# A change to a kernel

A Trainium2 kernel in Tile. Each change is traced through the code before it is run; then its result is given, and at the end why.

## The inputs

From the reference program:

~~~python
D_MODEL = 2048
BATCH = 1
SEQ = 256
DEPTH = 1
HEAD_DIM = 128
N_ATTN_HEADS = 8
ATTN_W = N_ATTN_HEADS * HEAD_DIM
DILATED_PATTERNS = ((128, 1), (512, 4), (2048, 16))
BAND_BLOCK = 128
N_GLA_HEADS = 4
GLA_DK = 128
GLA_DV = 256
GLA_KW = N_GLA_HEADS * GLA_DK
GLA_VW = N_GLA_HEADS * GLA_DV
GLA_GATE_RANK = 16
GLA_TAU = 16.0
GLA_CHUNK = 64
MIX_COLS = 3 * ATTN_W + 2 * GLA_KW + 2 * GLA_VW + GLA_GATE_RANK
N_MEM = 256
N_XATTN_HEADS = 4
XATTN_W = N_XATTN_HEADS * HEAD_DIM
D_FF = 5632
ROPE_THETA = 10000.0
EPS = 1e-6
NEG = -1e30
kernel_name = "hybrid_dilated_gla_macaron_layer"
_drawn_inputs = setup_inputs
def setup_inputs(seed: int = 0) -> dict:
    key = jax.random.key(seed)
    ks = iter(jax.random.split(key, 32))
    L = DEPTH
    def w(shape, fan_in):
        return jax.random.normal(next(ks), shape, jnp.float32) * (fan_in ** -0.5)
    def gain(shape):
        return 1.0 + 0.02 * jax.random.normal(next(ks), shape, jnp.float32)
    return {
        "x": jax.random.normal(next(ks), (BATCH, SEQ, D_MODEL), jnp.float32),
        "mem": jax.random.normal(next(ks), (BATCH, N_MEM, D_MODEL), jnp.float32),
        "ffn1_norm": gain((L, D_MODEL)),
        "ffn1_w_gate": w((L, D_MODEL, D_FF), D_MODEL),
        "ffn1_w_up": w((L, D_MODEL, D_FF), D_MODEL),
        "ffn1_w_down": w((L, D_FF, D_MODEL), D_FF),
        "mix_norm": gain((L, D_MODEL)),
        "w_in": w((L, D_MODEL, MIX_COLS), D_MODEL),
        "attn_q_norm": gain((L, HEAD_DIM)),
        "attn_k_norm": gain((L, HEAD_DIM)),
        "gla_w_gate2": w((L, GLA_GATE_RANK, GLA_KW), GLA_GATE_RANK),
        "gla_b_gate2": 0.01 * jax.random.normal(next(ks), (L, GLA_KW), jnp.float32),
        "gla_out_norm": gain((L, GLA_DV)),
        "w_out": w((L, ATTN_W + GLA_VW, D_MODEL), ATTN_W + GLA_VW),
        "xattn_norm": gain((L, D_MODEL)),
        "mem_norm": gain((L, D_MODEL)),
        "xattn_w_q": w((L, D_MODEL, XATTN_W), D_MODEL),
        "xattn_w_k": w((L, D_MODEL, XATTN_W), D_MODEL),
        "xattn_w_v": w((L, D_MODEL, XATTN_W), D_MODEL),
        "xattn_q_norm": gain((L, HEAD_DIM)),
        "xattn_k_norm": gain((L, HEAD_DIM)),
        "xattn_w_o": w((L, XATTN_W, D_MODEL), XATTN_W),
        "ffn2_norm": gain((L, D_MODEL)),
        "ffn2_w_gate": w((L, D_MODEL, D_FF), D_MODEL),
        "ffn2_w_up": w((L, D_MODEL, D_FF), D_MODEL),
        "ffn2_w_down": w((L, D_FF, D_MODEL), D_FF),
    }
def setup_inputs(seed=0):
    import zlib
    import numpy as np
    out = dict(_drawn_inputs(seed))
    spreads = {}
    factors = {'ffn1_norm': 5.372,
     'mix_norm': 3.38,
     'attn_q_norm': 8.0,
     'attn_k_norm': 8.0,
     'gla_b_gate2': 8.0,
     'gla_out_norm': 7.755,
     'xattn_norm': 8.0,
     'mem_norm': 8.0,
     'xattn_q_norm': 8.0,
     'xattn_k_norm': 8.0,
     'ffn2_norm': 7.815}
    for name, (base, spread) in spreads.items():
        noise = np.random.default_rng([zlib.crc32(name.encode()), seed]).standard_normal(out[name].shape)
        drawn = base * np.exp(spread * noise) if base else spread * noise
        out[name] = __import__('jax').numpy.asarray(drawn.astype(out[name].dtype))
    for name, factor in factors.items():
        out[name] = (out[name] * factor).astype(out[name].dtype)
    return out
~~~

## The kernel

This version passes the check below.

~~~python
from contextlib import ExitStack
import concourse.bass as bass
import concourse.tile as tile
from concourse import mybir
from concourse.masks import make_identity
from concourse._compat import with_exitstack
F32 = mybir.dt.float32
F32R = mybir.dt.float32r
U32 = mybir.dt.uint32
AF = mybir.ActivationFunctionType
ALU = mybir.AluOpType
AX = mybir.AxisListType
PSUM = bass.MemoryType.PSUM
P = 128
S = 256
TT = S // P
D = 2048
NC = D // 512
FF = 5632
NF = FF // 512
EPS = 1e-6
NEG = 1e30
HD = 128
CH = 64
WPRI = 200
WARM = 10
WB = 4
G0 = 2
MEM0 = 1
MEMC = 2
MEMS = 3
PR0 = 2
PR1 = 17
VA = 17
XK = 7
MEML = 3
SCD = 1
SCI = 1
ROPE = 8
XPRI = 170
UB = 20
MRAW = 2
MB = 16
SB = 6
WRAW = 3
FRAW = 3
FWB = 3
PARTS = ((0, 1, 2, 3), (4, 5, 6, 7), (8, 9, 10))
@with_exitstack
def layer_kernel(ctx: ExitStack, tc: tile.TileContext, A: dict, out: bass.AP):
    nc = tc.nc
    V, SC, G, PE, SY = nc.vector, nc.scalar, nc.gpsimd, nc.tensor, nc.sync
    con = ctx.enter_context(tc.tile_pool(name="con", bufs=1))
    wp = ctx.enter_context(tc.tile_pool(name="wp", bufs=1))
    sp = ctx.enter_context(tc.tile_pool(name="sp", bufs=SB))
    st = ctx.enter_context(tc.tile_pool(name="st", bufs=16))
    pa = ctx.enter_context(tc.tile_pool(name="pa", bufs=4, space=PSUM))
    pm = ctx.enter_context(tc.tile_pool(name="pm", bufs=4, space=PSUM))
    phase = {}
    places = list(range(WRAW))
    def open_phase(name, half_step):
        phase.update(half_step=half_step, pool=tc.alloc_tile_pool(name=name, bufs=1, reuse_waits="tile"))
        for tag in ("wh", "wl"):
            if half_step:
                FT(tag, FWB, [P, 4, 512], F32R, tag)
            else:
                FT(tag, WB, [P, 2, 512], F32R, tag)
        if half_step:
            phase["side"] = phase["pool"]
            for i in range(WRAW, WRAW + FRAW):
                FT(f"raw{i}", 1, [P, 4, 512], F32, "raw")
                places.append(i)
            FT("h", 8, [P, 4, S], F32, "h")
    def open_side(name):
        phase["side"] = tc.alloc_tile_pool(name=name, bufs=1, reuse_waits="tile")
    def close_side():
        phase["side"].release()
        places[:] = [i for i in places if i < WRAW]
    def raw_tile(place, shape):
        pool = wp if place < WRAW else phase["side"]
        return pool.tile(shape, F32, tag=f"raw{place}", name="raw", bufs=1)
    def close_phase():
        places[:] = [i for i in places if i < WRAW]
        phase["pool"].release()
    def U(shape, dt, name):
        return phase["pool"].tile(shape, dt, tag="u", name=name, bufs=UB)
    def FT(tag, bufs, shape, dt, name):
        return phase["pool"].tile(shape, dt, tag=tag, name=name, bufs=bufs)
    def W2(shape, name, dt=F32):
        return sp.tile(shape, dt, tag="w", name=name)
    def ST(n, name):
        return st.tile([P, n], F32, tag="st", name=name)
    def PM(shape, name):
        return pm.tile(shape, F32, tag="ps", name=name)
    pend = []
    def later(n, fn):
        pend.append([n, fn])
    def tick():
        due = []
        for e in pend:
            e[0] -= 1
            if e[0] <= 0:
                due.append(e)
        for e in due:
            pend.remove(e)
            e[1]()
    issued = {}
    def in_turn(key, ins):
        if key in issued:
            tc.add_manual_dep(ins.ins, issued[key], mybir.DependencyInfo(
                mybir.DependencyClass.NoSync, mybir.DependencyReason.DATA), reason="weights in turn")
        issued[key] = ins.ins.name
    gain = con.tile([P, 82], F32, name="gain")
    xload, wload = [], []
    open_phase("half1", True)
    with tc.high_priority(100000):
        SY.dma_start(gain, A["gains"])
        for i, (W, g) in enumerate((("gate", 0), ("up", 0), ("gate", 1))):
            raw = raw_tile(i, [P, 4, 512])
            wload.append(raw)
            step = 2 if i else 1
            if i != 1:
                xr = FT("h", 8, [P, 4, S], F32, "xr")
                xload.append(xr)
            for k in range(0, 4, step):
                if i != 1:
                    SY.dma_start(xr[:, k:k + step], A["xT"][g, :, k:k + step])
                SY.dma_start(raw[:, k:k + step], A[f"ffn1_w_{W}"][0, g, :, k:k + step])
    xs = [con.tile([P, TT, 512], F32, name=f"x{c}") for c in range(NC)]
    def load(W, c, g):
        place = places.pop(0)
        if wload:
            return wload.pop(0), place
        with tc.high_priority(WPRI):
            raw = raw_tile(place, list(W.shape[-3:]))
            in_turn("load", SY.dma_start(raw, W[c, g]))
        return raw, place
    def split(wh, wl, src):
        return SC.copy(wh, src), V.tensor_sub(wl, src, wh.bitcast(F32))
    def wsplit(wh, wl, src):
        for key, ins in zip(("cast", "sub"), split(wh, wl, src)):
            in_turn(key, ins)
    def wgroup(W, c, g, fine=None, step=None):
        raw, place = load(W, c, g)
        places.append(place)
        n = W.shape[-1]
        kn = W.shape[-2]
        whole = phase["half_step"]
        m = kn if whole else kn // 2
        for h in range(1 if whole else 2):
            with tc.high_priority(WPRI):
                wh, wl = (FT(x, FWB if whole else WB, [P, m, n], F32R, x) for x in ("wh", "wl"))
                for i in range(0, m, step or m):
                    d = slice(i, i + (step or m))
                    if fine:
                        fine(m * h + i)
                    wsplit(wh[:, d], wl[:, d], raw[:, m * h + d.start:m * h + d.stop])
            ks = [(kn * g + m * h + kk, wh[:, kk], wl[:, kk]) for kk in range(m)]
            for i in range(0, m, kn // 2):
                yield ks[i:i + kn // 2]
    def mm3(acc, lhs, half, first, last, ts=range(TT), seeded=False):
        for t in ts:
            for i, (k, wh, wl) in enumerate(half):
                lh, ll = lhs(k, t)
                PE.matmul(acc[t], lh, wh, start=first and i == 0, stop=False, skip_group_check=seeded)
                PE.matmul(acc[t], lh, wl, start=False, stop=False, skip_group_check=seeded)
                PE.matmul(acc[t], ll, wh, start=False, stop=last and i == len(half) - 1, skip_group_check=seeded)
    def whole(acc, lhs, group, last):
        for i, j in ((0, 0), (1, 0), (0, 1)):
            for t in range(TT):
                for n, w in enumerate(group):
                    PE.matmul(acc[t], lhs(w[0], t)[i], w[1 + j], start=False,
                              stop=last and j == 1 and n == len(group) - 1, skip_group_check=True)
            if i or j:
                tick()
    def new_sums():
        return tuple(phase["side"].tile([P, 2, 4, S], F32R, tag=n, name=n, bufs=1) for n in ("sh", "sl"))
    def sums_of(ga, gb):
        t0, t1 = slice(0, P), slice(P, S)
        sums = new_sums()
        if phase["half_step"]:
            fa, fb = (FT("h", 8, [P, 4, S], F32, n) for n in ("fa", "fb"))
        else:
            fa, fb = (raw_tile(i, [P, 4, S]) for i in (WRAW, WRAW + 1))
        for f, (h, l) in ((fa, ga), (fb, gb)):
            V.tensor_add(f, h.bitcast(F32), l.bitcast(F32))
        V.tensor_sub(fb[:, :, t1], fa[:, :, t1], fb[:, :, t1])
        V.tensor_sub(fa[:, :, t1], fa[:, :, t0], fa[:, :, t1])
        V.tensor_sub(fa[:, :, t0], fb[:, :, t1], fa[:, :, t0])
        V.tensor_add(fb[:, :, t0], fb[:, :, t0], fa[:, :, t0])
        for i, f in enumerate((fa, fb)):
            split(*(x[:, i] for x in sums), f)
        return sums
    def product(acc, lhs, w, start):
        first = start
        for i, j in ((0, 0), (1, 0), (0, 1)):
            for k in range(4):
                PE.matmul(acc, lhs(k)[i], w[k][j], start=first, stop=j == 1 and k == 3, skip_group_check=not start)
                first = False
        tick()
    def strassen(Wl, cl, Wr, cr, lhs, ab, sums, groups, mid=None, last=False):
        a, b = ab
        (ral, pal), (rar, par) = load(Wl, cl, a), load(Wr, cr, a)
        (rbr, pbr), (rbl, pbl) = load(Wr, cr, b), load(Wl, cl, b)
        places.extend((pbl, par, pbr))
        def parts(src):
            large = phase["half_step"]
            m, w = 4 if large else 2, []
            for k in range(0, 4, m):
                with tc.high_priority(WPRI):
                    wh, wl = (FT(x, FWB if large else WB, [P, m, 512], F32R, x) for x in ("wh", "wl"))
                    wsplit(wh, wl, src[:, k:k + m])
                w += [(wh[:, i], wl[:, i]) for i in range(m)]
            return w
        def add(dst, x, y):
            with tc.high_priority(WPRI):
                V.tensor_add(dst, x, y)
        def accumulate(dst, x):
            with tc.high_priority(WPRI):
                G.dma_start(dst, x, accum_op=ALU.add)
        def of(g, t):
            return lambda k: lhs(4 * g + k, t)
        def s_(i):
            g, t = ((1, 1), (0, 0), (0, 1), (1, 0))[i]
            return lambda k: tuple(x[:, g, k, t * P:(t + 1) * P] for x in sums)
        x, y = PM([P, 512], "x"), PM([P, 512], "y")
        c0l, c0r, c1r = (pa.tile([P, 512], F32, tag="acc", name="acc") for _ in range(3))
        product(x, of(a, 0), parts(ral), True)
        with tc.high_priority(WPRI):
            SC.copy(c0l, x)
        add(ral, ral, rar)
        accumulate(rar, rbr)
        product(y, s_(0), parts(ral), True)
        with tc.high_priority(WPRI):
            ys = W2([P, 512], "ys")
            SC.copy(ys, y)
        add(ral, ral, rbr)
        product(x, s_(1), parts(ral), False)
        with tc.high_priority(WPRI):
            V.tensor_sub(c0r, ys, x)
        product(c0l, of(b, 0), parts(rbl), False)
        accumulate(ral, rbl)
        product(x, s_(2), parts(rar), False)
        with tc.high_priority(WPRI):
            V.tensor_sub(c1r, ys, x)
        product(c0r, s_(3), parts(rbr), False)
        if mid:
            mid()
        accs = ((c0l, x), (c0r, c1r))
        for i, g in enumerate(groups):
            end = i == len(groups) - 1
            for j, (acc, W, c) in enumerate(zip(accs, (Wl, Wr), (cl, cr))):
                if last and end and j:
                    both = [w for half in wgroup(W, c, g) for w in half]
                    for t in range(TT):
                        mm3(acc, lhs, both, False, True, (t,), seeded=True)
                    break
                both = [w for half in wgroup(W, c, g) for w in half]
                whole(acc, lhs, both, end)
                if i == j == 0:
                    places.append(pal)
                    product(x, of(b, 1), parts(ral), False)
        return accs
    def proj(W, c, lhs, groups):
        n = W.shape[-1]
        acc = [pa.tile([P, n], F32, tag="acc", name="acc") for _ in range(TT)]
        groups = list(groups)
        for i, g in enumerate(groups):
            for h, half in enumerate(wgroup(W, c, g)):
                mm3(acc, lhs, half, i == 0 and h == 0, i == len(groups) - 1 and h == 1)
                tick()
        return acc
    def plain_pair(Wl, cl, Wr, cr, lhs, groups, fine=None):
        accs = tuple(tuple(pa.tile([P, 512], F32, tag="acc", name="acc") for _ in range(TT)) for _ in range(2))
        for i, g in enumerate(groups):
            for acc, W, c in zip(accs, (Wl, Wr), (cl, cr)):
                own = fine if i == 0 and acc is accs[0] else None
                for h, half in enumerate(wgroup(W, c, g, own, 1 if own else 2)):
                    mm3(acc, lhs, half, i == 0 and h == 0, i == len(groups) - 1 and h == 1)
                    tick()
                if fine and acc is accs[0] and g < NC - 1:
                    fine(4 * g + 4)
        return accs
    def split_from_psum(hi, lo, ps):
        SC.copy(hi, ps)
        V.tensor_sub(lo, ps, hi.bitcast(F32))
    xT = {}
    def xtiles(c):
        hi = con.tile([P, 4, S], F32R, name=f"xTh{c}", tag=f"xTh{c}")
        lo = con.tile([P, 4, S], F32R, name=f"xTl{c}", tag=f"xTl{c}")
        xT[c] = (hi, lo)
        return hi, lo
    def packed_load(src, k0, n):
        xr = U([P, n, S], F32, "xr")
        SY.dma_start(xr, src[k0 // 4, :, k0 % 4:k0 % 4 + n])
        return xr
    def packed(xr, k0, n, hi, lo, g0):
        if n == 1:
            SC.activation(xr[:, 0], xr[:, 0], AF.Copy, scale=gain[:, g0 + k0:g0 + k0 + 1])
        else:
            G.tensor_tensor(xr, xr, gain[:, g0 + k0:g0 + k0 + n].unsqueeze(2).broadcast_to([P, n, S]), op=ALU.mult)
        SC.copy(hi, xr)
        V.tensor_sub(lo, xr, hi.bitcast(F32))
    def sumsq(c, src, ss):
        for t in range(TT):
            junk = W2([P, 512], "junk")
            SC.activation(junk, src[:, t], AF.Square, accum_out=ss[:, t, c:c + 1])
    def norm_chunk(c, src, g0, ss):
        sumsq(c, src, ss)
        def turn():
            hi, lo = xtiles(c)
            for t in range(TT):
                tp = PM([P, 4, P], "tp")
                for j in range(4):
                    PE.transpose(tp[:, j], src[:, t, j * P:(j + 1) * P], ident)
                xg = W2([P, 4, P], "xg")
                V.tensor_tensor(xg, tp, gain[:, g0 + 4 * c:g0 + 4 * c + 4].unsqueeze(2).broadcast_to([P, 4, P]),
                                op=ALU.mult)
                sl = slice(t * P, (t + 1) * P)
                SC.copy(hi[:, :, sl], xg)
                V.tensor_sub(lo[:, :, sl], xg, hi[:, :, sl].bitcast(F32))
        later(1 + 2 * (c % 2), turn)
    def lhs_x(k, t):
        hi, lo = xT[k // 4]
        sl = slice(t * P, (t + 1) * P)
        return hi[:, k % 4, sl], lo[:, k % 4, sl]
    def rpow(dst, src):
        G.tensor_tensor(dst, src, mhalf[:, :src.shape[1]], op=ALU.pow)
    def rstd_of(ss, name):
        tot = ST(TT, name + "t")
        V.tensor_reduce(tot, ss, axis=AX.X, op=ALU.add)
        ms = ST(TT, name + "m")
        V.tensor_scalar(ms, tot, 1.0 / D, EPS, op0=ALU.mult, op1=ALU.add)
        r = con.tile([P, TT], F32, name=name)
        rpow(r, ms)
        return r
    def new_ss(name):
        return con.tile([P, TT, NC], F32, name=name)
    def ffn(pre, r, after, fine=None, last=False):
        wg, wu, wd = (A[f"{pre}_w_{n}"] for n in ("gate", "up", "down"))
        hT = {}
        def turn(f, hs):
            hi, lo = (FT("h", 8, [P, 4, S], F32R, n) for n in ("hTh", "hTl"))
            for t in range(TT):
                tp = PM([P, 4, P], "tp")
                for j in range(4):
                    PE.transpose(tp[:, j], hs[t][:, j * P:(j + 1) * P], ident)
                sl = slice(t * P, (t + 1) * P)
                with tc.high_priority(WPRI):
                    split_from_psum(hi[:, :, sl], lo[:, :, sl], tp)
            hT[f] = (hi, lo)
        def lhs_h(k, t):
            sl = slice(t * P, (t + 1) * P)
            return tuple(p[:, k % 4, sl] for p in hT[k // 4])
        sums = kept = None
        for part in PARTS:
            end = part is PARTS[-1]
            hsums = []
            def sums_h():
                with tc.high_priority(WPRI):
                    hsums.append(sums_of(hT[part[0]], hT[part[1]]))
            def sums_back():
                with tc.high_priority(WPRI):
                    hsums.append(new_sums())
                    for x, d in zip(hsums[-1], kept):
                        G.dma_start(x.bitcast(F32), d)
            for f in part:
                plain = sums is None
                if plain:
                    gate, upv = plain_pair(wg, f, wu, f, lhs_x, range(NC), fine)
                    with tc.high_priority(120):
                        sums = sums_of(xT[2], xT[3])
                    if callable(r):
                        r = r()
                else:
                    gate, upv = strassen(wg, f, wu, f, lhs_x, (2, 3), sums, (0, 1),
                                         mid=sums_h if f == part[-1] else None)
                sg, hs = [], []
                with tc.high_priority(WPRI):
                    for t in range(TT):
                        s = W2([P, 512], "sg")
                        SC.activation(s, gate[t], AF.Silu, scale=r[:, t:t + 1])
                        sg.append(s)
                    for t in range(TT):
                        h = W2([P, 512], "h")
                        V.scalar_tensor_tensor(h, upv[t], r[:, t:t + 1], sg[t], op0=ALU.mult, op1=ALU.mult)
                        hs.append(h)
                later(2, lambda f=f, hs=hs: turn(f, hs))
                if plain:
                    kept = [tc.dram_tile([P, 2, 4, S], F32, name=f"{pre}_{n}") for n in ("sh", "sl")]
                    for x, d in zip(sums, kept):
                        G.dma_start(d, x.bitcast(F32))
            for c in range(0, NC, 2):
                accs = strassen(wd, c, wd, c + 1, lhs_h, part[:2], hsums[0], part[2:],
                                mid=sums_back if c and not end else None, last=last and end and c == NC - 2)
                for d, acc in zip((c, c + 1), accs):
                    for t in range(TT):
                        V.scalar_tensor_tensor(xs[d][:, t], acc[t], 0.5, xs[d][:, t], op0=ALU.mult, op1=ALU.add)
                    if end:
                        after(d)
            sums = hsums[-1]
    def head_scale(acc, r, r2, t, scale_in, sign, name):
        sq = W2([P, 4, HD], "sq")
        SC.activation(sq, acc.rearrange("p (h d) -> p h d", d=HD), AF.Square)
        ss = ST(4, name + "s")
        V.tensor_reduce(ss, sq, axis=AX.X, op=ALU.add)
        ms = ST(4, name + "m")
        a, b = (1.0, HD * EPS) if scale_in else (1.0 / HD, EPS)
        V.tensor_scalar(ms, ss, r2[:, t:t + 1], None, op0=ALU.mult)
        V.tensor_scalar(ms, ms, a, b, op0=ALU.mult, op1=ALU.add)
        rs = ST(4, name + "r")
        rpow(rs, ms)
        f = ST(4, name + "f")
        V.tensor_scalar(f, rs, r[:, t:t + 1], sign, op0=ALU.mult, op1=ALU.mult)
        return f
    def squared(r, name):
        r2 = con.tile([P, TT], F32, name=name)
        V.tensor_mul(r2, r, r)
        return r2
    mhalf = con.tile([P, P], F32, name="mhalf")
    V.memset(mhalf, -0.5)
    warm = ST(1, "warm")
    SC.activation(warm, mhalf[:, 0:1], AF.Silu)
    wps = PM([P, P], "wps")
    for i in range(WARM):
        PE.matmul(wps, mhalf, mhalf, start=True, stop=True)
    ident = con.tile([P, P], F32, name="ident")
    make_identity(nc, ident)
    def first(k):
        if k < 4:
            if k == 0:
                xtiles(0)
            hi, lo = xT[0]
            packed(xload[0][:, k:k + 1], k, 1, hi[:, k:k + 1], lo[:, k:k + 1], 0)
            if k == 3:
                xload.pop(0)
        else:
            with tc.high_priority(WPRI):
                hi, lo = xtiles(k // 4)
                if xload:
                    xr = xload.pop(0)
                else:
                    xr = FT("h", 8, [P, 4, S], F32, "xr")
                    SY.dma_start(xr, A["xT"][k // 4])
                if k > 4:
                    for c in (k // 2 - 4, k // 2 - 3):
                        SY.dma_start(xs[c], A["x"][0, :, c * 512:(c + 1) * 512].rearrange("(t p) d -> p t d", p=P))
                for j in (0, 2):
                    packed(xr[:, j:j + 2], k + j, 2, hi[:, j:j + 2], lo[:, j:j + 2], 0)
    def load_x():
        ss1 = new_ss("ss1")
        for c in range(NC):
            with tc.high_priority(XPRI - 34 * c):
                sumsq(c, xs[c], ss1)
        return rstd_of(ss1, "r1")
    ss2 = new_ss("ss2")
    ffn("ffn1", load_x, lambda c: norm_chunk(c, xs[c], 16, ss2), fine=first)
    r2 = rstd_of(ss2, "r2")
    close_phase()
    open_phase("middle", False)
    win = A["w_in"]
    r2sq = squared(r2, "r2sq")
    rq = con.tile([P, TT], F32, name="rq")
    V.tensor_scalar(rq, r2, float(HD) ** -0.5, None, op0=ALU.mult)
    graw = U([P, 16, 16], F32, "graw")
    SY.dma_start(graw, A["w_rank"])
    ghl = U([P, 16, 32], F32R, "ghl")
    SC.copy(ghl[:, :, 0:16], graw)
    V.tensor_sub(ghl[:, :, 16:32], graw, ghl[:, :, 0:16].bitcast(F32))
    wg2 = U([33, 512], F32, "wg2")
    SY.dma_start(wg2, A["w_rank2"])
    glrT = U([33, S], F32, "glrT")
    G.memset(glrT[32:33, :], 1.0)
    keep = U([P, P], F32, "keep")
    G.memset(keep, 1.0)
    G.memset(keep.rearrange("p (c j) -> p c j", j=CH)[:, :, 0:1], 0.0)
    hm = con.tile([P, 2], F32, name="hm")
    G.memset(hm, 0.0)
    G.memset(hm[0:CH, 0:1], 1.0)
    G.memset(hm[CH:P, 1:2], 1.0)
    cm = U([P, P], U32, "cm")
    SY.dma_start(cm, A["c_chunk"])
    gon = U([P, 256], F32, "gon")
    SY.dma_start(gon, A["gla_out_norm"][0].partition_broadcast(P))
    cnt = U([P, 384], F32, "cnt")
    SY.dma_start(cnt, A["c_count"])
    off = U([P, 384], F32, "off")
    SY.dma_start(off, A["c_mask"])
    open_side("pairs")
    xsums = sums_of(xT[0], xT[1])
    places.extend(range(WRAW, WRAW + MRAW))
    def pair(c):
        return strassen(win, c, win, c + 1, lhs_x, (0, 1), xsums, (2, 3))
    def per_t(name):
        return [U([P, 4, P], F32, name) for _ in range(TT)]
    eb, enb, edec = per_t("eb"), per_t("enb"), per_t("edec")
    qeT, keT, kdT = per_t("qeT"), per_t("keT"), per_t("kdT")
    def gated(which, c):
        acc = proj(win, c, lhs_x, range(4))
        sc_ = []
        for t in range(TT):
            qs = U([P, 512], F32, "qs")
            SC.activation(qs, acc[t], AF.Copy, scale=(rq if which == "q" else r2)[:, t:t + 1])
            sc_.append(qs)
        def turn():
            for t in range(TT):
                tp = PM([P, 4, P], "tp")
                for j in range(4):
                    PE.transpose(tp[:, j], sc_[t][:, j * P:(j + 1) * P], ident)
                if which == "q":
                    V.tensor_mul(qeT[t], tp, eb[t])
                else:
                    V.tensor_mul(keT[t], tp, enb[t])
                    V.tensor_mul(kdT[t], tp, edec[t])
        return turn
    q_turn = gated("q", 6)
    r2b = con.tile([P, TT, 32], F32, name="r2b")
    V.tensor_copy(r2b, r2.unsqueeze(2).broadcast_to([P, TT, 32]))
    gps = PM([32, S], "gps")
    for k in range(16):
        hi, lo = xT[k // 4]
        PE.matmul(gps, ghl[:, k], hi[:, k % 4], start=(k == 0), stop=False)
        PE.matmul(gps, ghl[:, k], lo[:, k % 4], start=False, stop=(k == 15))
    rps = PM([32, S], "rps")
    for t in range(TT):
        PE.matmul(rps[:, t * P:(t + 1) * P], r2b[:, t], ident, start=True, stop=True)
    rrow = W2([32, S], "rrow")
    SC.copy(rrow, rps)
    V.tensor_mul(glrT[0:32, :], gps, rrow)
    def decays():
        zps, lzs = [], []
        for t in range(TT):
            zp = PM([P, 4, P], "zp")
            for h in range(4):
                PE.matmul(zp[:, h], wg2[:, h * P:(h + 1) * P], glrT[:, t * P:(t + 1) * P], start=True, stop=True)
            zps.append(zp)
        for t in range(TT):
            lz = U([P, 4, P], F32, "lz")
            SC.activation(lz, zps[t], AF.Abs)
            lzs.append(lz)
        for t in range(TT):
            SC.activation(lzs[t], lzs[t], AF.Exp, scale=-1.0)
        for t in range(TT):
            SC.activation(lzs[t], lzs[t], AF.Ln, bias=1.0)
        for t in range(TT):
            la = U([P, 4, P], F32, "la")
            V.scalar_tensor_tensor(la, zps[t], 0.0, lzs[t], op0=ALU.min, op1=ALU.subtract)
            cb = U([P, 4, P], F32, "cb")
            for h in range(4):
                V.tensor_tensor_scan(cb[:, h], keep, la[:, h], 0.0, op0=ALU.mult, op1=ALU.add)
            cb4 = cb.rearrange("p h (c j) -> p (h c) j", j=CH)
            bd = U([P, 8, CH], F32, "bd")
            V.tensor_tensor(bd, cb4[:, :, CH - 1:CH].broadcast_to([P, 8, CH]), cb4, op=ALU.subtract)
            SC.activation(eb[t], cb, AF.Exp, scale=1.0 / 16.0)
            SC.activation(enb[t], cb, AF.Exp, scale=-1.0 / 16.0)
            SC.activation(edec[t].rearrange("p h (c j) -> p (h c) j", j=CH), bd, AF.Exp, scale=1.0 / 16.0)
    later(1, decays)
    later(7, q_turn)
    k_turn = gated("k", 7)
    kd = []
    def kd_turn():
        for t in range(TT):
            tp = PM([P, 4, P], "tp")
            for j in range(4):
                PE.transpose(tp[:, j], kdT[t][:, j], ident)
            for c in range(2 if t == 0 else 1):
                k_ = U([P, 4, P], F32, "kd")
                SC.activation(k_, tp, AF.Copy, scale=hm[:, c:c + 1])
                kd.append(k_)
    at = per_t("at")
    for t in range(TT):
        G.memset(at[t], 0.0)
    def gated_scores():
        for t in range(TT):
            ap = PM([P, 4, P], "ap")
            for h in range(4):
                PE.matmul(ap[:, h], keT[t][:, h], qeT[t][:, h], start=True, stop=True)
            V.copy_predicated(at[t], cm.unsqueeze(1).broadcast_to([P, 4, P]), ap)
    later(1, k_turn)
    later(3, gated_scores)
    later(4, kd_turn)
    vg = [[U([P, 512], F32, "vg") for _ in range(TT)] for _ in range(2)]
    og = [[FT("og", 4, [P, 512], F32, "og") for _ in range(TT)] for _ in range(2)]
    sts = {}
    orr = {}
    def states(p2):
        for c in range(3):
            t, j = c // 2, c % 2
            dsp = PM([P, 2, 256], "dsp")
            for hh in range(2):
                PE.matmul(dsp[:, hh], kd[c][:, 2 * p2 + hh], vg[p2][t][:, hh * 256:hh * 256 + 256], start=True, stop=True)
            sh = U([P, 2, 256], F32, "sh")
            if c == 0:
                SC.copy(sh, dsp)
            else:
                for hh in range(2):
                    V.scalar_tensor_tensor(sh[:, hh], sts[p2, c - 1][:, hh],
                                           eb[t][:, 2 * p2 + hh, j * CH + CH - 1:j * CH + CH], dsp[:, hh],
                                           op0=ALU.mult, op1=ALU.add)
            sts[p2, c] = sh
    def outputs(p2):
        oss = ST(4, "oss")
        for t in range(TT):
            op = PM([P, 2, 256], "op")
            for hh in range(2):
                h = 2 * p2 + hh
                PE.matmul(op[:, hh], at[t][:, h], vg[p2][t][:, hh * 256:hh * 256 + 256], start=True, stop=True)
                for c in (2 * t, 2 * t + 1):
                    if c:
                        rows = slice((c % 2) * CH, (c % 2) * CH + CH)
                        PE.matmul(op[rows, hh], qeT[t][:, h, rows], sts[p2, c - 1][:, hh], start=False,
                                  stop=False, skip_group_check=True)
            SC.copy(og[p2][t], op.rearrange("p a b -> p (a b)"))
            for hh in range(2):
                junk = W2([P, 256], "junk")
                SC.activation(junk, og[p2][t][:, hh * 256:hh * 256 + 256], AF.Square,
                              accum_out=oss[:, 2 * t + hh:2 * t + hh + 1])
        om = ST(4, "om")
        V.tensor_scalar(om, oss, 1.0 / 256, EPS, op0=ALU.mult, op1=ALU.add)
        rr = con.tile([P, 4], F32, name=f"orr{p2}")
        rpow(rr, om)
        orr[p2] = rr
    for p2 in range(2):
        acc = proj(win, 8 + p2, lhs_x, range(4))
        for t in range(TT):
            SC.activation(vg[p2][t], acc[t], AF.Copy, scale=r2[:, t:t + 1])
        later(1, lambda p2=p2: states(p2))
        later(3, lambda p2=p2: outputs(p2))
    mT = {}
    def gate_turn(p2, o2s):
        for t in range(TT):
            hi = U([P, 4, P], F32R, "mTh")
            lo = U([P, 4, P], F32R, "mTl")
            tp = PM([P, 4, P], "tp")
            for j in range(4):
                PE.transpose(tp[:, j], o2s[t][:, j * P:(j + 1) * P], ident)
            split_from_psum(hi, lo, tp)
            mT[2 + p2, t] = (hi, lo)
    gb = W2([P, 4, HD], "gb")
    SY.dma_start(gb.rearrange("p a d -> p (a d)"), A["rope_gains"].partition_broadcast(P))
    tab = per_t("tab")
    for t in range(TT):
        SY.dma_start(tab[t], A["c_rope"][t * P:(t + 1) * P])
        G.tensor_tensor(tab[t], tab[t], gb, op=ALU.mult)
    T = {}
    pn = {}
    def roped(which, g, i, c):
        acc = proj(win, c, lhs_x, range(4))
        qns = []
        for t in range(TT):
            f = head_scale(acc[t], r2, r2sq, t, which == "q", 1.0, which)
            un = W2([P, 4, 2, 64], "un")
            for h in range(4):
                SC.activation(un[:, h].rearrange("p s d -> p (s d)"), acc[t][:, h * HD:(h + 1) * HD], AF.Copy,
                              scale=f[:, h:h + 1])
            a_ = tab[t][:, 2 * i].unsqueeze(1).broadcast_to([P, 4, HD])
            t1 = W2([P, 4, HD], "t1")
            G.tensor_tensor(t1, un.rearrange("p h s d -> p h (s d)"), a_, op=ALU.mult)
            t2 = W2([P, 4, 2, 64], "t2")
            for s in range(2):
                b_ = tab[t][:, 2 * i + 1, 64 * s:64 * s + 64].unsqueeze(1).broadcast_to([P, 4, 64])
                V.tensor_tensor(t2[:, :, s], un[:, :, 1 - s], b_, op=ALU.mult)
            qn = U([P, 4, HD], F32, "qn")
            V.tensor_add(qn, t1, t2.rearrange("p h s d -> p h (s d)"))
            qns.append(qn)
        def turn():
            for h0 in (0, 2):
                tp = PM([P, 2, TT, P], "tp")
                for j in range(2):
                    for t in range(TT):
                        PE.transpose(tp[:, j, t], qns[t][:, h0 + j], ident)
                dst = U([P, 2, S], F32, which + "T")
                SC.copy(dst, tp.rearrange("p a t d -> p a (t d)"))
                T[which, g, h0] = dst
        later(ROPE, turn)
    def scores(g, h0):
        qT, kT = T["q", g, h0], T["k", g, h0]
        for j in range(2):
            h = h0 + j
            sc = PM([P, 384], "sc")
            PE.matmul(sc[:, 0:128], qT[:, j, 0:128], kT[:, j, 0:128], start=True, stop=True)
            PE.matmul(sc[:, 128:384], qT[:, j, 128:256], kT[:, j, :], start=True, stop=True)
            s_ = W2([P, 384], "s_")
            mn = ST(2, "mn")
            den = ST(2, "den")
            p_ = W2([P, 384], "p_")
            pc = U([P, 384], F32, "pc")
            for t, sl in ((0, slice(0, 128)), (1, slice(128, 384))):
                V.tensor_tensor_reduce(s_[:, sl], sc[:, sl], off[:, sl], 1.0, 3e38, ALU.add, ALU.min, mn[:, t:t + 1])
                SC.activation(p_[:, sl], s_[:, sl], AF.Exp, bias=mn[:, t:t + 1], scale=-1.0)
                V.scalar_tensor_tensor(pc[:, sl], p_[:, sl], 1.0, cnt[:, sl], op0=ALU.mult, op1=ALU.mult,
                                       accum_out=den[:, t:t + 1])
            rd = ST(2, "rd")
            V.reciprocal(rd, den)
            for t, sl in ((0, slice(0, 128)), (1, slice(128, 384))):
                SC.activation(pc[:, sl], pc[:, sl], AF.Copy, scale=rd[:, t:t + 1])
            pn[g, h] = pc
    def probs_turn(g):
        for h in range(4):
            tp = PM([P, 3, P], "tp")
            for j in range(3):
                PE.transpose(tp[:, j], pn[g, h][:, j * P:(j + 1) * P], ident)
            pT = U([P, 3, P], F32, "pT")
            SC.copy(pT, tp)
            pn[g, h] = pT
    def attend(g, va):
        for h0 in (0, 2):
            hi = U([P, 2, S], F32R, "mTh")
            lo = U([P, 2, S], F32R, "mTl")
            op = PM([P, 2, S], "op")
            for j in range(2):
                h = h0 + j
                hs = slice(h * HD, (h + 1) * HD)
                PE.matmul(op[:, j], va[0][:, hs], pn[g, h][:, 0:2].rearrange("p a b -> p (a b)"), start=True, stop=False)
                PE.matmul(op[:, j, 128:256], va[1][:, hs], pn[g, h][:, 2], start=False, stop=True)
            split_from_psum(hi, lo, op)
            mT[g, "h", h0] = (hi, lo)
    def lhs_m(k, t):
        g = k // 4
        if g >= 2:
            return tuple(p[:, k % 4] for p in mT[g, t])
        return tuple(p[:, k % 2, t * P:(t + 1) * P] for p in mT[g, "h", k % 4 // 2 * 2])
    roped("q", 0, 0, 0)
    roped("k", 0, 1, 2)
    later(ROPE + SCD, lambda: scores(0, 0))
    later(ROPE + SCD + SCI, lambda: scores(0, 2))
    roped("q", 1, 0, 1)
    roped("k", 1, 1, 3)
    later(ROPE + SCD, lambda: scores(1, 0))
    later(ROPE + SCD + SCI, lambda: scores(1, 2))
    later(PR0, lambda: probs_turn(0))
    later(PR1, lambda: probs_turn(1))
    for p2, acc in enumerate(pair(10)):
        o2s = []
        for t in range(TT):
            sr = W2([P, 2, 256], "sr")
            SC.activation(sr, acc[t].rearrange("p (a b) -> p a b", b=256), AF.Silu, scale=r2[:, t:t + 1])
            gs_ = W2([P, 2, 256], "gsr")
            G.tensor_tensor(gs_, sr, gon.unsqueeze(1).broadcast_to([P, 2, 256]), op=ALU.mult)
            o2 = U([P, 512], F32, "o2")
            for hh in range(2):
                vs = slice(hh * 256, hh * 256 + 256)
                V.scalar_tensor_tensor(o2[:, vs], og[p2][t][:, vs], orr[p2][:, 2 * t + hh:2 * t + hh + 1], gs_[:, hh],
                                       op0=ALU.mult, op1=ALU.mult)
            o2s.append(o2)
        later(G0 + 2 * p2, lambda p2=p2, o2s=o2s: gate_turn(p2, o2s))
    later(VA, lambda: attend(0, va[0]))
    later(VA + 1, lambda: attend(1, va[1]))
    va = []
    for acc in pair(4):
        va.append([])
        for t in range(TT):
            v_ = FT("va", 4, [P, 512], F32, "va")
            SC.activation(v_, acc[t], AF.Copy, scale=r2[:, t:t + 1])
            va[-1].append(v_)
    close_side()
    open_side("mem")
    ssm = new_ss("ssm")
    mm = {}
    def mem_chunk(c):
        xrs = [packed_load(A["memT"], 4 * c + j, 2) for j in (0, 2)]
        def split():
            for j in (0, 2):
                hi, lo = (phase["side"].tile([P, 2, S], F32R, tag="m", name=n, bufs=MB) for n in ("memh", "meml"))
                packed(xrs[j // 2], 4 * c + j, 2, hi, lo, 48)
                mm[2 * c + j // 2] = (hi, lo)
        later(MEML, split)
    def mem_sq(c):
        for t in range(TT):
            mr = U([P, 512], F32, "mr")
            SY.dma_start(mr, A["mem"][0, t * P:(t + 1) * P, c * 512:(c + 1) * 512])
            junk = W2([P, 512], "junk")
            SC.activation(junk, mr, AF.Square, accum_out=ssm[:, t, c:c + 1])
    def lhs_mem(k, t):
        return tuple(p[:, k % 2, t * P:(t + 1) * P] for p in mm[k // 2])
    def heads_T(acc, r, rsq, which, gcol, n):
        uns = []
        for t in range(TT):
            f = head_scale(acc[t], r, rsq, t, which == "q", -1.0 if which == "q" else 1.0, "x" + which)
            un = U([P, 4, HD], F32, "un")
            for h in range(4):
                SC.activation(un[:, h], acc[t][:, h * HD:(h + 1) * HD], AF.Copy, scale=f[:, h:h + 1])
            uns.append(un)
        def turn():
            for h0 in (0, 2):
                tp = PM([P, 2, TT, P], "tp")
                for j in range(2):
                    for t in range(TT):
                        PE.transpose(tp[:, j, t], uns[t][:, h0 + j], ident)
                dst = U([P, 2, S], F32, which + "T")
                SC.activation(dst, tp.rearrange("p a t d -> p a (t d)"), AF.Copy, scale=gain[:, gcol:gcol + 1])
                T["x" + which, h0] = dst
        later(n, turn)
    ss3 = new_ss("ss3")
    for c in range(NC):
        later(MEM0 + MEMS * c, lambda c=c: mem_chunk(c))
        later(MEM0 + 1 + MEMS * c, lambda c=c: mem_sq(c))
    for c in range(NC):
        if c == MEMC:
            acc = proj(A["xattn_w_k"], 0, lhs_mem, range(4))
            rm = rstd_of(ssm, "rm")
            rmsq = squared(rm, "rmsq")
            heads_T(acc, rm, rmsq, "k", 81, XK)
        acc = proj(A["w_out"], c, lhs_m, (2, 3, 0, 1))
        for t in range(TT):
            V.tensor_add(xs[c][:, t], acc[t], xs[c][:, t])
        norm_chunk(c, xs[c], 32, ss3)
    r3 = rstd_of(ss3, "r3")
    r3sq = squared(r3, "r3sq")
    acc = proj(A["xattn_w_q"], 0, lhs_x, range(4))
    heads_T(acc, r3, r3sq, "q", 80, 3)
    xp = {}
    def xscores(h0):
        for h in (h0, h0 + 1):
            sc = PM([P, TT, S], "sc")
            for t in range(TT):
                PE.matmul(sc[:, t], T["xq", h0][:, h - h0, t * P:(t + 1) * P], T["xk", h0][:, h - h0], start=True, stop=True)
            mn = ST(2, "mn")
            V.tensor_reduce(mn, sc, axis=AX.X, op=ALU.min)
            den = ST(2, "den")
            p_ = U([P, TT, S], F32, "p_")
            for t in range(TT):
                SC.activation(p_[:, t], sc[:, t], AF.Exp, bias=mn[:, t:t + 1], scale=-1.0, accum_out=den[:, t:t + 1])
            rd = ST(2, "rd")
            V.reciprocal(rd, den)
            for t in range(TT):
                V.tensor_scalar(p_[:, t], p_[:, t], rd[:, t:t + 1], None, op0=ALU.mult)
            xp[h] = p_
    def xprobs_turn(h0):
        for h in (h0, h0 + 1):
            tp = PM([P, 2, TT, P], "tp")
            for t in range(TT):
                for j in range(2):
                    PE.transpose(tp[:, j, t], xp[h][:, t, j * P:(j + 1) * P], ident)
            pT = U([P, 2, S], F32, "pT")
            SC.copy(pT, tp.rearrange("p a b c -> p a (b c)"))
            xp[h] = pT
    later(4, lambda: xscores(0))
    later(5, lambda: xscores(2))
    later(6, lambda: xprobs_turn(0))
    later(7, lambda: xprobs_turn(2))
    ox = {}
    def xattend(h0, vm):
        hi = U([P, 2, S], F32R, "oh")
        lo = U([P, 2, S], F32R, "ol")
        op = PM([P, 2, S], "op")
        for a in range(2):
            for j in range(2):
                PE.matmul(op[:, a], vm[:, j, a * HD:(a + 1) * HD], xp[h0 + a][:, j], start=(j == 0), stop=(j == 1))
        split_from_psum(hi, lo, op)
        ox[h0 // 2] = (hi, lo)
    def lhs_o(k, t):
        return tuple(p[:, k % 2, t * P:(t + 1) * P] for p in ox[k // 2])
    for hv in range(2):
        acc = proj(A["xattn_w_v"], hv, lhs_mem, range(2))
        vm = U([P, TT, 256], F32, "vm")
        for t in range(TT):
            SC.activation(vm[:, t], acc[t], AF.Copy, scale=rm[:, t:t + 1])
        later(3 if hv == 0 else 1, lambda hv=hv, vm=vm: xattend(2 * hv, vm))
    ss4 = new_ss("ss4")
    wo = A["xattn_w_o"]
    for c in range(0, NC, 2):
        pair = (c, c + 1)
        acc = {d: [pa.tile([P, 512], F32, tag="acc", name="acc") for _ in range(TT)] for d in pair}
        gens = {d: wgroup(wo, d, 0) for d in pair}
        for h in range(2):
            for d in pair:
                mm3(acc[d], lhs_o, next(gens[d]), h == 0, h == 1)
                tick()
        for d in pair:
            for t in range(TT):
                V.tensor_add(xs[d][:, t], acc[d][t], xs[d][:, t])
            norm_chunk(d, xs[d], 64, ss4)
    r4 = rstd_of(ss4, "r4")
    close_side()
    close_phase()
    def store(c):
        for t in range(TT):
            SC.dma_start(out[0, t * P:(t + 1) * P, c * 512:(c + 1) * 512], xs[c][:, t])
    open_phase("half2", True)
    ffn("ffn2", r4, store, last=True)
    close_phase()
    assert not pend
def _pack(w, n=512):
    import numpy as np
    w = np.asarray(w)
    kn = 2048 // n
    K, N = w.shape
    return np.ascontiguousarray(w.reshape(K // (P * kn), kn, P, N // n, n).transpose(3, 0, 2, 1, 4))
def _columns(x):
    import numpy as np
    return np.ascontiguousarray(np.asarray(x).T.reshape(NC, 4, P, S).transpose(0, 2, 1, 3))
def _layouts(a):
    import numpy as np
    a = {k: np.asarray(v) for k, v in a.items()}
    r = {"x": a["x"], "mem": a["mem"], "xT": _columns(a["x"][0]), "memT": _columns(a["mem"][0])}
    for n in ("ffn1_w_gate", "ffn1_w_up", "ffn1_w_down", "w_out", "xattn_w_q", "xattn_w_k", "xattn_w_o",
              "ffn2_w_gate", "ffn2_w_up", "ffn2_w_down"):
        r[n] = _pack(a[n][0])
    r["xattn_w_v"] = _pack(a["xattn_w_v"][0], 256)
    r["w_in"] = _pack(a["w_in"][0][:, :6144])
    r["w_rank"] = np.ascontiguousarray(a["w_in"][0][:, 6144:].reshape(16, P, 16).transpose(1, 0, 2))
    r["w_rank2"] = np.concatenate([a["gla_w_gate2"][0], a["gla_w_gate2"][0], a["gla_b_gate2"]], axis=0)
    cols = [a[n][0].reshape(16, P).T for n in ("ffn1_norm", "mix_norm", "xattn_norm", "mem_norm", "ffn2_norm")]
    cols += [a[n].T for n in ("xattn_q_norm", "xattn_k_norm")]
    r["gains"] = np.ascontiguousarray(np.concatenate(cols, axis=1))
    r["gla_out_norm"] = a["gla_out_norm"]
    g = []
    for n in ("attn_q_norm", "attn_k_norm"):
        v = a[n][0]
        g += [v, v[64:], v[:64]]
    r["rope_gains"] = np.concatenate(g)
    return r
def _constants():
    import numpy as np
    half = HD // 2
    inv = np.float32(10000.0) ** (-np.arange(half, dtype=np.float32) / np.float32(half))
    ang = np.arange(S, dtype=np.float32)[:, None] * inv.astype(np.float32)[None, :]
    cos, sin = np.cos(ang), np.sin(ang)
    a, b = np.concatenate([cos, cos], 1), np.concatenate([-sin, sin], 1)
    rope = np.stack([-a, -b, a, b], axis=1).astype(np.float32)
    i, j = np.arange(S)[:, None], np.arange(S)[None, :]
    cnt = np.zeros((S, S), np.float32)
    for w, r in ((128, 1), (512, 4), (2048, 16)):
        cnt += (j <= i) & ((i - j) % r == 0) & ((i - j) // r <= w // r)
    cnt = np.concatenate([cnt[:P, :P], cnt[P:]], axis=1)
    mask = np.where(cnt > 0, 0.0, NEG).astype(np.float32)
    k, q = np.arange(P)[:, None], np.arange(P)[None, :]
    chunk = ((k <= q) & (k // CH == q // CH)).astype(np.uint32)
    return {"c_rope": rope, "c_count": cnt, "c_mask": mask, "c_chunk": chunk}
def kernel(**inputs):
    import numpy as _np
    import concourse.bacc as _bacc
    import concourse.tile as _tile
    from concourse import mybir as _mybir
    from concourse.bass_utils import run_bass_kernel_spmd as _run
    nc = _bacc.Bacc("TRN2", target_bir_lowering=False, num_devices=1)
    arrays, args = {}, {}
    for name, a in list(_layouts(inputs).items()) + list(_constants().items()):
        a = _np.ascontiguousarray(a)
        arrays[f"in_{name}_dram"] = a
        args[name] = nc.dram_tensor(f"in_{name}_dram", a.shape, _mybir.dt.from_np(a.dtype), kind="ExternalInput").ap()
    out = nc.dram_tensor("out_0_dram", (1, S, D), F32, kind="ExternalOutput").ap()
    with _tile.TileContext(nc) as tc:
        layer_kernel(tc, args, out)
    r = _run(nc, [arrays], core_ids=[0])
    return r.results[0]["out_0_dram"]
~~~

## The check

Each version is built for the chip and then run in the instruction-level simulator with its race detector on. The run must end, and the outputs must be finite and agree with the reference within bounds. A version can fail by a data race, a semaphore race, a deadlock, NaN or inf, wrong values, a read of memory that it has not written, or a refusal by the build. The simulator fills memory that was never written with NaN and refuses most reads of bytes that still belong to an earlier tile. Tile gives a tile its slot at its first write; tiles of one tag take their slots in the order in which the code first writes them, while other ready work may be reordered; a deadlock over slots is found when the kernel is built.

## Change 1, to the kernel above

~~~diff
--- before.py
+++ after.py
@@ -30,8 +30,8 @@
 MEMC = 2
 MEMS = 3
 PR0 = 2
-PR1 = 17
-VA = 17
+PR1 = 19
+VA = 16
 XK = 7
 MEML = 3
 SCD = 1
@@ -620,12 +620,6 @@
         rr = con.tile([P, 4], F32, name=f"orr{p2}")
         rpow(rr, om)
         orr[p2] = rr
-    for p2 in range(2):
-        acc = proj(win, 8 + p2, lhs_x, range(4))
-        for t in range(TT):
-            SC.activation(vg[p2][t], acc[t], AF.Copy, scale=r2[:, t:t + 1])
-        later(1, lambda p2=p2: states(p2))
-        later(3, lambda p2=p2: outputs(p2))
     mT = {}
     def gate_turn(p2, o2s):
         for t in range(TT):
@@ -730,6 +724,12 @@
     later(ROPE + SCD + SCI, lambda: scores(1, 2))
     later(PR0, lambda: probs_turn(0))
     later(PR1, lambda: probs_turn(1))
+    for p2 in range(2):
+        acc = proj(win, 8 + p2, lhs_x, range(4))
+        for t in range(TT):
+            SC.activation(vg[p2][t], acc[t], AF.Copy, scale=r2[:, t:t + 1])
+        later(1, lambda p2=p2: states(p2))
+        later(3, lambda p2=p2: outputs(p2))
     for p2, acc in enumerate(pair(10)):
         o2s = []
         for t in range(TT):
~~~

### Trace

1. The diff, hunk by hunk.
 - `PR1` 17→19 and `VA` 17→16: tick delays of `probs_turn(1)` and of the two `attend` calls. They affect tag `u` (`UB = 20`) and PSUM tag `ps` (4).
 - Removed block: `proj(win, 8 + p2, ...)`, the `vg` writes, and `later` for `states` and `outputs`. It touches `u`, `ps`, `acc` and `og`.
 - The same block is re-added after the four `roped` calls and `later(PR1, ...)`, before `pair(10)`.

2. `VA`. Is `va[0]` filled when `attend(0, va[0])` runs? One strassen ticks 6 times before `mid`, 8 times in its four `whole` calls and once for the last product, 15 in all. The delay of 16 is registered just before `pair(4)`, so it fires at the first tick of the `w_out` projection, after `va[-1].append(v_)`. `lhs_m` reaches group 0 after tick 4. Closed.

3. `PR1`. Take ticks from the start of the moved block.
 - `proj` 8 gives 1–8 and `proj` 9 gives 9–16; `pair(10)` begins at 17.
 - `scores(1,0)` fires at 9 and `scores(1,2)` at 10, while `probs_turn(1)` fires at 19, so `pn[1, h]` exists.
 - `outputs(1)` also fires at 19, before `orr[1]` is read at the end of `pair(10)`. Closed.

4. The early gated closures. `k_turn`, `gated_scores` and `kd_turn` now fire at ticks 1, 3 and 4 of `roped("q", 0, 0, 0)`. `states(0)` still follows them. Values are intact.

5. Does `u` hold the longer lives?
 - Before `k_turn`: cm, gon, cnt, off, eb 2, enb 2, edec 2, qeT 2, qs 2, at 2, tab 2 = 18. keT and kdT for t=0 make 20 at most, then qs, enb and edec go.
 - After `kd_turn`: gon, cnt, off, eb 2, qeT 2, at 2, kd 3, tab 2 = 14.
 - Group 0 adds qT 2 and kT 2, and group 1's q adds qn 2, giving 20.

6. `scores(0,0)` wants `pc` as number 21. Does it stall for ever? The PE matmuls of j=1 do not need `pc`. Once they run, qT and kT of that h0 are released. `scores(0,2)` is alike. For `turn` of q1, both transposes can precede the copies, releasing two qn. For k1, each `tab[t]` is read for the last time before that `qn` is written. `probs_turn(0)` swaps each pc for a pT. All close, with no spare slot.

7. After tick 8: gon, cnt, off (3), eb 2, qeT 2, at 2, kd 3 = 12; pT of group 0, 4; qT 2 and kT 2 of group 1; total 20. `vg[0]` wants two. The `scores(1,0)` matmuls can run first, releasing qT and kT of h0=0, and `vg[0]` takes those. Total again 20, with qT and kT of h0=2 still held.

8. Next in tag order is `pc` of head (1,0). Who can release a slot?
 - gon waits for `pair(10)`; pT waits for `attend(0)`.
 - kd and eb wait for `states(1)`; at and qeT wait for `outputs(1)`; vg waits for `outputs(0)`.
 - cnt waits for the pc writes, and off for the last head's reduce.
 - Only the matmuls of `scores(1,2)` on qT and kT remain.

9. Can those matmuls run ahead? They need `ps` slots. At tick 9 `scores(1,0)` comes before `states(0)`, so the `ps` order is sc(h0), sc(h1), dsp0, dsp1, dsp2, then at tick 10 sc(h2), sc(h3).
 - sc(h0) can be drained by both reduces without `pc`.
 - sc(h1) is drained by a reduce whose `mn` is a new tile of tag `st`. Tag order there is mn, den, rd of h0, then mn of h1. `den` is first written by the `accum_out` of the `scalar_tensor_tensor` that writes `pc`. So mn(h1) waits for pc(h0), and sc(h1) stays.
 - dsp0 is read by `SC.copy(sh, dsp)`, and sh comes after pc in `u`. dsp1 and dsp2 wait for later sh tiles.
 - sc(h1), dsp0, dsp1 and dsp2 fill all four `ps` slots, so sc(h2) never gets one.

10. The cycle: pc(h0) needs a `u` slot from qT/kT of h0=2; their readers need a `ps` slot; its four holders need pc(h0) first. In the old order the gated work had released eb, qeT, at and kd before the scores, so `u` had room.

11. Remaining places. From tick 17, `x` holds one `ps` slot and `states(1)` three. kd tiles are released by the dsp matmuls, so that part would move. Operands and engines are unchanged in the moved lines, and tile data dependences keep values ordered.

12. The only fault found is the slot cycle at ticks 9–10, which reordering of ready work does not break. The forecast is a deadlock found while the kernel is built, before any value is compared.

Verdict before the run: it deadlocks (chance of passing: 6 in 100).

### Result

The version deadlocked.

~~~text
DeadlockException: Deadlock detected!
Tile pc_6418 (needed by I-6421, InstTensorScalarPtr from kernel.py::685) is waiting for a slot of tag 'u' of pool 'middle' (bufs=20); all of that tag's slots are held by at_5301, at_5302, cnt_4849, eb_4870, eb_4871, gon_4847, kT_6387, kd_5422, kd_5424, kd_5431, off_4851, pT_6253, pT_6259, pT_6265, pT_6271, qT_6165, qeT_4876, qeT_4877, vg_5305, vg_5306.
Tile sc_6480 (needed by I-6481, InstMatmult from kernel.py::675) is waiting for a slot of tag 'ps' of pool 'pm' (bufs=4); all of that tag's slots are held by dsp_6447, dsp_6452, dsp_6458, sc_6429.
Tile raw_6911 (needed by I-6912, InstDMACopy from kernel.py::136) is waiting for a slot of tag 'raw1' of pool 'wp' (bufs=1); all of that tag's slots are held by raw_6653.
Tile wh_6723 (needed by I-6725, InstTensorCopy from kernel.py::139) is waiting for a slot of tag 'wh' (without tag= or offset=, a tile's tag is its name) of pool 'middle' (bufs=4); all of that tag's slots are held by wh_6660, wh_6664, wh_6700, wh_6704.
If the tiles on a line above must be live at the same time, raise bufs= for their tag or give some of them another tag.
  line 944, in kernel: with _tile.TileContext(nc) as tc:
~~~

## Trying a fix

Steps 7 to 10 found this cycle: `pc_6418` is pc(h0), the two `vg` among the 20 holders are `vg[0]`, and `sc_6429` with three `dsp` fills `ps`. A repair must free two `u` slots; tag `va`, idle until after `pair(10)`, can hold `vg`.

~~~diff
--- before.py
+++ after.py
@@ -580,5 +580,5 @@
     later(3, gated_scores)
     later(4, kd_turn)
-    vg = [[U([P, 512], F32, "vg") for _ in range(TT)] for _ in range(2)]
+    vg = [[FT("va", 4, [P, 512], F32, "vg") for _ in range(TT)] for _ in range(2)]
     og = [[FT("og", 4, [P, 512], F32, "og") for _ in range(TT)] for _ in range(2)]
     sts = {}
~~~

With 18 slots held, both `pc` of `scores(1, 0)` fit. The first two `sh` take the qT and kT slots of h0=2; the third takes the first one's after `op` of t=0, which needs no later `sh`. `outputs(1)` ends the `vg` reads before the `va` writes, and no space is added. `u` stays full at ticks 9 to 11, so a miscounted life could deadlock again; the count still favours a pass. Chance of passing: 77 in 100.

The patched version passed the check.

The run confirms that moving `vg` to tag `va` cures the fault: the build ends and the outputs agree, though the patched version was not run on a chip. The moved block and both delays stay. In return the `va` writes now also wait for the last `vg` reads, which the code places earlier, in `outputs(1)`. The tick-by-tick slot count in the forecast is not shown by a pass.

## Why change 1 failed

The deciding rule comes from the stated check: tiles of one tag are first written in code order, so ready work behind a waiting tile can help only if each new tile that it writes can get a slot and stands behind no unwritten tile of its own tag, whether that tag is full or not, as `mn` of h1 stood behind `den` of h0 in `st`.

On a chip. The build stops while the instructions are being ordered, so no program exists and nothing reaches a chip.

The trace in hindsight. Step 9 decided it, resting on the counts in steps 7 and 8; step 10 closed the cycle. The failing run settles the full `u` tag and the four `ps` holders as counted. The `st` link that keeps `sc_6429` undrained is derived from the code; no printed line names it. The closures of `VA` and `PR1` in steps 2 and 3 were first run in the patched version, which keeps both values and passes.

To carry over. When a block that consumes and frees long-lived tiles is moved past other producers of the same tag, count the tag's live tiles at each later first write. Then check whether the readers that would free a slot need a slot of another tag whose holders wait on that same write, or a new tile that stands behind a waiting one in its own tag. A tag with large enough slots that is idle over that stretch can take some of the tiles.
